# A change to a kernel

A Trainium2 kernel in raw Bass. Each change is traced through the code before it is run; then its result is given, and at the end why.

## The inputs

From the reference program:

~~~python
D_MODEL = 1024
BATCH = 1
SEQ = 256
DEPTH = 2
N_EVEN = (DEPTH + 1) // 2
N_ODD = DEPTH // 2
HEAD_DIM = 64
ATT_HEADS = D_MODEL // (2 * HEAD_DIM)
ATT_WIDTH = ATT_HEADS * HEAD_DIM
ROPE_DIM = HEAD_DIM // 4
ROPE_THETA = 500000.0
DILATED_BRANCHES = ((128, 1), (512, 4), (2048, 16))
ATT_BLOCK = 128
NEG_INF = -1e30
SSM_WIDTH = D_MODEL - ATT_WIDTH
SSM_GROUP = 16
SSM_GROUPS = SSM_WIDTH // SSM_GROUP
SSM_STATE = 64
EVEN_IN = 3 * ATT_WIDTH + SSM_WIDTH
LRU_WIDTH = D_MODEL
LRU_BLOCKS = 4
LRU_BLOCK_DIM = LRU_WIDTH // LRU_BLOCKS
CONV_WIDTH = 4
RG_C = 8.0
FFN_HIDDEN = -(-8 * D_MODEL // (3 * 256)) * 256
NORM_EPS = 1e-6
GRID_W = 64
ROPE_THETA_2 = 10000.0
Q_BLOCK = 128
EPS = 1e-6
N_MIXERS = 2
N_MEM = 256
MEM_HEADS = 4
MEM_HEAD_DIM = 128
MEM_W = MEM_HEADS * MEM_HEAD_DIM
MLA_HEADS = 8
MLA_Q_RANK = 384
MLA_KV_RANK = 256
MLA_NOPE = 128
MLA_ROPE = 64
MLA_V = 128
MLA_IN_W = MLA_Q_RANK + MLA_KV_RANK + MLA_ROPE
GQA_HEADS = 8
GQA_KV_HEADS = 2
GQA_HEAD_DIM = 128
def setup_inputs(seed=0):
    out = dict(first_inputs(seed))
    for name, value in second_inputs(seed + 1).items():
        if name != "x":
            out[name + "_2"] = value
    return out
def setup_inputs(seed=0):
    import zlib
    import numpy as np
    out = dict(_drawn_inputs(seed))
    spreads = {}
    factors = {'s5_a_re': 8.0,
     'rg_conv_b': 2.902,
     'rg_b_r': 8.0,
     'rg_b_i': 8.0,
     'mem_norm_2': 8.0,
     'norm_mix_2': 6.133,
     'memq_norm_2': 8.0,
     'memk_norm_2': 8.0,
     'mla_q_a_norm_2': 8.0,
     'mla_kv_a_norm_2': 8.0,
     'mla_q_norm_2': 8.0,
     'mla_k_norm_2': 8.0,
     'gqa_q_norm_2': 8.0,
     'gqa_k_norm_2': 8.0}
    for name, (base, spread) in spreads.items():
        noise = np.random.default_rng([zlib.crc32(name.encode()), seed]).standard_normal(out[name].shape)
        drawn = base * np.exp(spread * noise) if base else spread * noise
        out[name] = __import__('jax').numpy.asarray(drawn.astype(out[name].dtype))
    for name, factor in factors.items():
        out[name] = (out[name] * factor).astype(out[name].dtype)
    return out
~~~

## The kernel

This version passes the check below. Parts that the changes do not touch are left out, as marked.

~~~python
import numpy as np
import concourse.bass as bass
from concourse import mybir
from collections import namedtuple
from contextlib import ExitStack
F = 2816
CH = 2048
NR = 3
NW = 3
EV_OUT = (0, 2, 4, 6)
OUT0 = (0, 2, 8, 10, 4, 6)
def cut(name, lead, k0, nk, cols):
# ... lines 13 to 74 left out
def pack(inputs, order):
    out = np.zeros((len(order), 128, CH), np.float32)
# ... lines 77 to 133 left out
def rope_tables(dim):
    row = np.repeat(np.arange(4, dtype=np.float32), 64)
    col = np.tile(np.arange(64, dtype=np.float32), 4)
    ax = dim // 2
    inv = (np.float32(10000.0) ** (-np.arange(0, ax, 2, dtype=np.float32) / np.float32(ax))).astype(np.float32)
    cs, sn = [], []
    for pos in (row, col):
# ... lines 141 to 172 left out
SIGNALS = """w0 w1 w2 hi lo used
    c_c c_id c_x0 c_x1 c_p c_i c_t c_B c_C c_m c_S c_bc c_tb c_gr c_mem c_o0 c_o1
    fills half turn hthi htlo x yg sq var rs hi2 rowsq hsq
# ... lines 176 to 192 left out
def program(nc, A, PLAN, NCH):
    f32, f32r, i32 = mybir.dt.float32, mybir.dt.float32r, mybir.dt.int32
    ALU, ACT, AX = mybir.AluOpType, mybir.ActivationFunctionType, mybir.AxisListType
    MUL, ADD, SUB = ALU.mult, ALU.add, ALU.subtract
# ... lines 197 to 202 left out
    with top:
        S = Signals(*[top.enter_context(nc.semaphore("s_" + n)) for n in SIGNALS.split()])
# ... lines 205 to 208 left out
        HTh, HTl = sb("HTh", [128, 8, 256], f32r), sb("HTl", [128, 8, 256], f32r)
        with ExitStack() as sc:
# ... lines 211 to 213 left out
            CQ_, _ = sb("CQ", [128, 16, 32]), sb("YAlgap", [128, 512])
# ... lines 215 to 217 left out
        RAW = sb("RAW", [128, NR, CH])
        WH, WL = sb("WH", [128, NW, CH], f32r), sb("WL", [128, NW, CH], f32r)
# ... lines 220 to 226 left out
        PS = top.enter_context(nc.psum_tensor("PS", [128, 8, 512], f32))
        def col(name, i=0, n=1):
            return cst[:, COL[name] + i:COL[name] + i + n]
# ... lines 230 to 332 left out
        def mem_tile(i, k):
            if i:
                return HTh, HTl, k
# ... lines 336 to 342 left out
        def x_n(ed, t, half):
            return 4 * (ed - 1) + 2 * t + half + 1
        def turn_n(ed, t, j):
            return 4 * ed + 2 * t + j + 1
        def htlo_n(ed, t, k):
            return 16 * ed + 8 * t + k + 1
# ... lines 349 to 353 left out
            return dict(parts=[(QTn[:, h, :], KTn[:, h, :]), (QTp[:, h // 2, :], KPT[:, h % 2, :])],
                        v=[VV[:, kt, 128 * h:128 * h + 128] for kt in range(2)], banks=(6, 7), at=128 * (h % 4))
        HEADS2 = [mla_head(h) for h in range(4)]
        HEADS2 += [dict(parts=[(QMT[:, h, :], KM[0][:, h, :])], v=[VM[0][:, kt, 128 * h:128 * h + 128] for kt in range(2)],
                        banks=(4, 5), at=128 * h) for h in range(4)]
        HEADS2 += [mla_head(h) for h in range(4, 8)]
        HEADS3 = [dict(parts=[(QTg[:, h, :], KTg[:, h // 4, :])],
                       v=[Zg[2][:, kt, 256 + 128 * (h // 4):384 + 128 * (h // 4)] for kt in range(2)],
                       banks=((6, 7), (4, 5))[h // 4], at=128 * (h % 4)) for h in range(8)]
        HEADS3 += [dict(parts=[(QMg[:, h, :], KM[1][:, h, :])], v=[VM[1][:, kt, 128 * h:128 * h + 128] for kt in range(2)],
                        banks=(6, 7), at=128 * h) for h in range(4)]
        def pe(e):
            def mm3(out, ah, al, bh, bl, start, stop):
                e.matmul(out, ah, bh, start=start, stop=False)
                e.matmul(out, ah, bl, start=False, stop=False)
                return e.matmul(out, al, bh, start=False, stop=stop)
            def transp(out, src):
                p = src.shape[0]
                return e.transpose(out, src, ident[0:p, 0:p])
            def product(c, out, src, k, t, w, start, stop):
                hi, lo = src
                ts = slice(128 * t, 128 * t + 128)
                return mm3(out, hi[:, k, ts], lo[:, k, ts], WH[:, c % NW, w], WL[:, c % NW, w], start, stop)
            def four(b, src, jp, before=None):
                for j in range(2):
                    for t in range(2):
                        if before:
                            before(j, t)
                        o = j * 256 + t * 128
                        tk = transp(PS[:, b, o:o + 128], src[:, t, 128 * (2 * jp + j):128 * (2 * jp + j) + 128])
                return tk
            def turn(ed, t, halves=(0, 1)):
                for j in halves:
                    if ed:
                        e.wait_ge(S.x, x_n(ed, t, j))
                    for i in range(4):
                        k = 4 * j + i
                        tk = transp(PS[:, 4 + 2 * t + j, 128 * i:128 * i + 128], X[:, t, 128 * k:128 * k + 128])
# ... lines 392 to 399 stand in the diff
                return e.matmul(out, HTl[:, k, ts], WH[:, c % NW, w], start=False, stop=k == 7)
            def first_edge():
                for c in range(2):
                    for t in range(2):
                        for i in range(4):
                            k = 4 * c + i
                            if t == 0 and c == 0:
                                e.wait_ge(S.lo, i + 1)
                            elif t == 0 and i == 0:
                                e.wait_ge(S.lo1, 1)
                            elif t == 0 and i == 2:
                                e.wait_ge(S.lo, 5)
                            tk = edge_product(0, c, PS[:, t, :], t, k, slice(512 * i, 512 * i + 512))
                            if c == 0 and t == 0 and i == 0:
                                e.wait_ge(S.c_x1, 16)
                                turn(0, 1, (0,))
                            elif c == 0 and t == 1 and i == 0:
                                turn(0, 1, (1,))
                    tk.then_inc(S.used, 1)
            def edge_mm(cs, per, N, banks, ed):
                for t in range(2):
                    for k in range(8):
                        c, w = cs[k // per], slice((k % per) * N, (k % per + 1) * N)
                        if t == 0 and k % per == 0:
                            e.wait_ge(S.lo, c + 4)
                        tk = edge_product(ed, c, PS[:, banks[t], 0:N], t, k, w)
                        if t == 0 and k == WHEN[ed]:
                            turn(ed, 1, (0,))
                        elif t == 0 and k == WHEN[ed] + 1:
                            turn(ed, 1, (1,))
                        elif t and k % per == per - 1:
                            tk.then_inc(S.used, 1)
            def rows_mm(cs, per, nkt, N, src, banks, before=None, hook=None, off=0, keep=None, at=None):
                k = 0
                for ci, c in enumerate(cs):
                    e.wait_ge(S.lo, c + 4)
                    last = min(k + per, nkt) - 1
                    while k <= last:
                        for t in range(2):
                            if before:
                                before(k, t)
                            w = slice(off + (k % per) * N, off + (k % per + 1) * N)
                            hi, lo, kk = src(k) if callable(src) else (*src, k)
                            tk = product(c, PS[:, banks[t], 0:N], (hi, lo), kk, t, w, k == 0, k == nkt - 1)
                        if k == last:
                            tk.then_inc(keep or S.used, 1)
                        for fn in at[k] if at and k in at else ():
                            fn()
                        k += 1
                    if hook:
                        hook(ci)
            def wide_mm(cs, ed, src_of, before, behind=None, free0=None):
                n = len(cs)
                def next_turn():
# ... lines 454 to 464 stand in the diff
                for ci, c in enumerate(cs[:-2]):
                    e.wait_ge(S.lo, c + 4)
                    before(ci)
                    for t in range(2):
                        for k in (2 * ci, 2 * ci + 1):
                            tk = both(c, k, t)
                    tk.then_inc(S.used, 1)
                    if ci == 0 and behind:
                        behind()
                for t in range(2):
                    for i in range(4):
                        c = cs[n - 2 + i // 2]
# ... lines 477 to 483 stand in the diff
                            tk.then_inc(S.used, 1)
            def ffn(f, ed):
                cs = PLAN[FFNS[f]]
                AN = FB[f][4]
                def fold(g):
                    b = 4 + g % 2
                    if g > 1:
                        e.wait_ge(S.ylo, fold_n(f, g - 2))
                    for t in range(2):
                        e.wait_ge(S.an, gt_n(f, g, t))
                        for j in range(2):
                            o = j * 256 + t * 128
                            tk = transp(PS[:, b, o:o + 128], AN[:, g % 2, t, 128 * j:128 * j + 128])
                    tk.then_inc(S.fold, 1)
                edge_mm(cs[0:2], 4, 512, FPAIRS[0], ed)
                for g in range(1, 11):
                    def freed(k, t):
                        if k == 0 and g > 2:
                            e.wait_ge(S.an, gt_n(f, g - 3, t))
                    rows_mm(cs[2 * g:2 * g + 2], 4, 8, 512, (HTh, HTl), FPAIRS[g % 3], freed)
                    fold(g - 1)
                wide_mm(cs[22:], ed + 1, lambda k: ydst(f, k), lambda ci: e.wait_ge(S.ylo, fold_n(f, ci)), lambda: fold(10))
            def b_turn():
                e.wait_ge(S.pd, PD["AB_"])
                for ri in range(2):
                    for q in range(4):
                        tk = transp(PS[:, 6 + ri, 128 * q:128 * q + 128], AB[:, ri, 4 * q:4 * q + 4, :].rearrange("p j c -> p (j c)"))
                tk.then_inc(S.bet, 1)
            def direct_terms():
                e.wait_ge(S.pd, PD["CF"])
                e.wait_ge(S.bbe, 2)
                for q in range(4):
                    for ri in range(2):
                        for j in range(4):
                            tk = e.matmul(PS[32 * j:32 * j + 32, 6, 32 * q:32 * q + 32], BS[:, ri, 4 * q + j, :], CFo[:, ri, 4 * q + j, :],
                                          start=q == 0 and ri == 0, stop=q == 3 and ri == 1)
                tk.then_inc(S.k0p, 1)
            def b_u(q):
                if q:
                    e.wait_ge(S.bread, q)
                for half in range(2):
                    if half:
                        e.wait_ge(S.bhalf, q + 1)
                    for par, B in enumerate((BBe, BB)):
                        for ri in range(2):
                            for j in (2 * half, 2 * half + 1):
                                rows, o = slice(32 * j, 32 * j + 32), 256 * half + 128 * ri
                                tk = e.matmul(PS[:, 4 + j % 2, o:o + 128], B[rows, ri, q, :], uT[rows, q, par:256:2],
                                              start=half == 0 and par == 0 and ri == 0, stop=half == 1 and par == 1 and ri == 1)
                    tk.then_inc(S.bu if half else S.bhalf, 1)
            def c_h(q):
# ... lines 535 to 540 left out
                for j in range(4):
                    rows = slice(32 * j, 32 * j + 32)
# ... lines 543 to 552 left out
            def glu():
# ... lines 554 to 556 left out
                for k in range(4):
                    for m in range(4):
                        w = slice(512 * k + 128 * m, 512 * k + 128 * m + 128)
                        tk = mm3(PS[:, 4 + m // 2, 256 * (m % 2):256 * (m % 2) + 256], WH[:, c % NW, w], WL[:, c % NW, w],
                                 YAh[:, 8 + k, :], YAl[:, 8 + k, :], k == 0 and m % 2 == 0, k == 3 and m % 2 == 1)
                tk.then_inc(S.used, 1)
            def attention0():
                def products(h):
                    b, pr = h % 2, slice(64 * (h % 2), 64 * (h % 2) + 64)
# ... lines 566 to 679 left out
            HT = (HTh, HTl)
            e.wait_ge(S.c_id, 16)
            e.wait_ge(S.c_x0, 16)
            turn(0, 0)
# ... lines 684 to 726 left out
            wide_mm(PLAN["ev_out"], 1, lambda k: (YAh, YAl, EV_OUT[k // 2] + k % 2), ev_ready, ev_behind)
# ... lines 728 to 736 left out
            def gates(i, bks, free):
# ... lines 738 to 740 left out
                for n in range(4):
                    free(n)
                    for j in range(2):
                        for k in range(2):
                            o = 512 * n + 256 * k + 128 * j
                            tk = mm3(PS[:, bks[n], 256 * j:256 * j + 256], WH[:, c % NW, o:o + 128], WL[:, c % NW, o:o + 128],
# ... lines 747 to 776 left out
            wide_mm(PLAN["od_out"], 3, lambda k: (YAh, YAl, k), out_ready, lambda: od_turn(3))
# ... lines 778 to 866 left out
            wide_mm(PLAN["out0"], 5, lambda k: (YAh, YAl, OUT0[k // 2] + k % 2), lambda ci: e.wait_ge(S.ol, 3 + ci), lambda: finish2(8))
# ... lines 868 to 885 left out
            def pvfree3(h):
                if h == 0:
                    e.wait_ge(S.z, ZEV["g1"] + 2)
                elif h == 4:
                    e.wait_ge(S.gout, GT["g3"] + 2)
            products3, attend3, finish3 = attention_ahead(20, HEADS3, P3, PT3, Y3, ready3, fill3, pvfree3)
            edge_mm(PLAN["gqa0"], 4, 512, (0, 1), 6)
            rows_mm(PLAN["gqa2"], 4, 8, 512, HT, (2, 3))
            rows_mm(PLAN["gqa1"], 4, 8, 512, HT, (6, 7), at={3: [lambda: gain_turn(Zg[0], "g0", (4, 5))]})
            rows_mm(PLAN["gqa3"], 4, 8, 512, HT, (4, 5), g3_free,
                    at={1: [lambda: gain_turn(Zg[2], "g2", (2, 3), k_ready3, 2)], 5: [lambda: products3(0)], 6: [lambda: products3(1)]})
            attend3()
            wide_mm(PLAN["out1"], 7, lambda k: (YAh, YAl, k), lambda ci: e.wait_ge(S.ol, 9 + ci), lambda: finish3(8))
            ffn(3, 7)
        def act(e):
            n_split = [1]
            def split_hi(c, w=slice(0, CH)):
                e.activation(WH[:, c % NW, w], RAW[:, c % NR, w], ACT.Copy).then_inc(S.hi, 1)
            def feed(c, ed=0):
                while n_split[0] <= min(c + NW, NCH - 1):
                    n = n_split[0]
                    e.wait_ge((S.w0, S.w1, S.w2)[n % NR], 16 * ((n - 1) // NR + 1))
                    if n >= NW:
                        e.wait_ge(S.used, n - NW + 1)
                    if ed:
                        e.activation(WH[:, n % NW, 0:1024], RAW[:, n % NR, 0:1024], ACT.Copy).then_inc(S.hi2, 1)
                        split_hi(n, slice(1024, CH))
                    else:
                        split_hi(n)
                    n_split[0] = n + 1
            def copy(out, src, scale=1.0):
                return e.activation(out, src, ACT.Copy, scale=scale)
            GAINS = (("norm_mix_pre", 0), ("norm_ffn_pre", 0), ("norm_mix_pre", 8), ("norm_ffn_pre", 8),
                     ("norm_mix_2", 0), ("norm_ffn_2", 0), ("norm_mix_2", 8), ("norm_ffn_2", 8))
            def turn(ed, t, then=None):
                name, gi = GAINS[ed]
                ts = slice(128 * t, 128 * t + 128)
                for j in range(2):
# ... lines 924 to 931 stand in the diff
                return e.activation(out, src, ACT.Square, scale=n ** -0.5, accum_out=total)
            def row_squares(ed):
                for t in range(2):
                    if t:
                        e.wait_ge(S.rowsq, 2 * ed + 1)
                    squares(JK[:, :], X[:, t, :], 1024, st[:, 2 + t:3 + t]).then_inc(S.rowsq, 1)
            def post_squares(ed, t):
                if ed == 3 and t == 0:
                    e.wait_ge(S.hsum, HSUM["memk0"])
                if t:
                    e.wait_ge(S.sq, 2 * (ed - 1) + 1)
                squares(JK[:, :].rearrange("p (a b) -> p a b", a=2), PS[:, 2 * t:2 * t + 2, :], 1024, st[:, t:t + 1]).then_inc(S.sq, 1)
            def edge_mm(cs, ed):
                turn(ed, 1)
                feed(cs[0] - 1)
                row_squares(ed)
                feed(cs[0])
            def rows_mm(cs, hook=None, last=True):
                for ci, c in enumerate(cs):
                    if last or ci < len(cs) - 1:
                        feed(c)
                    if hook:
                        hook(ci)
            def wide_mm(cs, ed, behind=None, after=()):
                post = 1 <= ed <= 4
                for ci, c in enumerate(cs[:-2]):
                    if ci == 0 and behind:
                        behind()
                    feed(c)
                    if ci < len(after):
                        after[ci]()
                if post:
                    e.wait_ge(S.half, ed)
                    post_squares(ed, 0)
                feed(cs[-2], ed if ed < 8 else 0)
                def second(j):
                    if post and j == 0:
                        e.wait_ge(S.used, cs[-1] + 1)
                        post_squares(ed, 1)
                if ed < 8:
                    turn(ed, 0, second)
            def ffn(f, ed, beside=None):
# ... lines 974 to 984 left out
                def fold(g):
                    hi, lo, j = ydst(f, 2 * g)
                    e.wait_ge(S.fold, fold_n(f, g))
                    copy(hi[:, j:j + 2, :], pair(4 + g % 2), 0.5).then_inc(S.yhi, 1)
# ... lines 989 to 997 left out
                wide_mm(cs[22:], ed + 1, lambda: fold(10))
# ... lines 999 to 1008 left out
            def evac(banks, dst, sem, n=512, scaled=True):
                for t in range(2):
                    copy(dst[:, t, 0:n], PS[:, banks[t], 0:n], st[:, 2 + t:3 + t] if scaled else 1.0).then_inc(sem, 1)
            def gain_turn(name, dst, gain, bks, tiles=4):
                for jp in range(tiles // 2):
                    e.wait_ge(S.gturn, GT[name] + jp + 1)
                    copy(dst(2 * jp), pair(bks[jp]), gain).then_inc(S.gout, 1)
            def mem_hi(i):
                for j in range(4):
                    e.wait_ge(S.mt, 4 * i + j + 1)
                    for k in (2 * j, 2 * j + 1):
                        hi, _, kk = mem_tile(i, k)
                        tk = copy(hi[:, kk, :], PS[:, MEM_BANKS[i][j], 256 * (k % 2):256 * (k % 2) + 256], col("mem_norm_2", k))
# ... lines 1022 to 1027 left out
            def mem_k(i, bks, kz):
                for t in range(2):
                    copy(kz[:, t, :], PS[:, bks[t], :], st[:, 16 + t:17 + t]).then_inc(S.kz, 1)
            def mem_v(i, bks):
                for t in range(2):
                    copy(VM[i][:, t, :], PS[:, bks[t], :], st[:, 16 + t:17 + t]).then_inc(S.vm, 1)
# ... lines 1034 to 1037 left out
            copy(st[:, 62:64], mh[:, 0:2])
            e.wait_ge(S.c_c, 16)
            e.activation(DT, col("s5_log_dt", 0, 16), ACT.Exp).then_inc(S.pa, 1)
            e.wait_ge(S.pd, PD["R"])
            e.activation(R, R, ACT.Exp).then_inc(S.pa, 1)
            def first_split(i):
                e.wait_ge((S.w0a, S.w0b, S.w0c, S.w0d)[i], 16)
                split_hi(0, slice(512 * i, 512 * i + 512))
            turn(0, 0, lambda j: first_split(j))
            first_split(2)
            first_split(3)
            def second_split(j):
                if j == 0:
                    e.wait_ge(S.w1, 16)
                    e.activation(WH[:, 1, 0:1024], RAW[:, 1, 0:1024], ACT.Copy).then_inc(S.hi1, 1)
                    split_hi(1, slice(1024, CH))
                    n_split[0] = 2
            turn(0, 1, second_split)
            def angles(q):
# ... lines 1057 to 1062 left out
                for j in range(4):
                    tk = copy(C[:, JJ[j], :], tt[:, 0:256:2], PH[:, 4 * q + j:4 * q + j + 1])
# ... lines 1065 to 1079 left out
            def gelu():
# ... lines 1081 to 1083 left out
                copy(YAh[:, 8:12, :], yq[:, :, :]).then_inc(S.gh, 1)
            def pairs(n, dst, banks, scale=1.0):
                for jp in range(2):
                    e.wait_ge(S.uq, 2 * n + jp + 1)
                    copy(dst[:, 2 * jp:2 * jp + 2, :], pair(banks[jp]), scale).then_inc(S.pairs, 1)
# ... lines 1089 to 1121 left out
            for ri in range(2):
                copy(BBe[:, ri, :, :], PS[:, 6 + ri, :].rearrange("p (q s) -> p q s", q=4)).then_inc(S.bbe, 1)
# ... lines 1124 to 1132 left out
            copy(K0[:, :, :], PS[:, 6, 0:128].rearrange("p (q o) -> p q o", q=4)).then_inc(S.k0, 1)
# ... lines 1134 to 1151 left out
            def attn_out(n, b, i0):
                e.wait_ge(S.ytp, n)
                copy(YAh[:, i0:i0 + 2, :], pair(b)).then_inc(S.oh, 1)
            def attention0():
                for h in range(10):
# ... lines 1157 to 1164 left out
                    if 0 <= h - 1 < 8:
# ... lines 1166 to 1169 left out
                        copy(dst[:, 0:256], src[:, 0:256])
                        copy(dst[:, 384:512], src[:, 384:512]).then_inc(S.pta, 1)
# ... lines 1172 to 1175 left out
            def gated():
# ... lines 1177 to 1181 left out
                copy(YAh[:, 4:8, :], T0[:, :, :]).then_inc(S.glua, 1)
            attention0()
            wide_mm(PLAN["ev_out"], 1, lambda: attn_out(2, 7, 2), (gated,))
            def decay_rates(g):
                if g == 1:
                    e.activation(L(0), col("rg_lam", 0, 8), ACT.Abs).then_inc(S.lama, 1)
# ... lines 1188 to 1191 left out
            def od_evac(g, pr):
                for t in range(2):
                    copy(ZN[:, g % 2, t, :], PS[:, pr[t], :], st[:, 2 + t:3 + t]).then_inc(S.zo, 1)
            def od_turn(g):
                for jp in range(2):
                    i0 = (4 * g + 2 * jp) % 8
                    e.wait_ge(S.zt, 2 * g + jp + 1)
                    if g < 2:
                        copy(XB[:, i0:i0 + 2, 3:259], pair(4 + jp))
                        for i in range(2):
                            tk = e.activation(XC[:, i0 + i, :], pair(4 + jp)[:, i, :], ACT.Identity,
                                              bias=col("rg_conv_b", i0 + i), scale=col("rg_conv_w", 24 + i0 + i))
# ... lines 1204 to 1206 left out
            def conv_parts(g):
                e.wait_ge(S.conv, g + 1)
                copy(YAh[:, 4 * g:4 * g + 4, :], XC[:, 4 * g:4 * g + 4, :]).then_inc(S.cph, 1)
            def gates_tanh(i, bks, ns):
                for n in ns:
# ... lines 1212 to 1215 left out
                    hb, gi = 2 * i + n // 2, n % 2
                    for j in range(2):
                        tk = e.activation((TR, TI)[gi][:, 2 * hb + j, :], PS[:, bks[n], 256 * j:256 * j + 256], ACT.Tanh,
                                          bias=L(gi)[:, 2 * hb + j:2 * hb + j + 1], scale=0.5)
# ... lines 1220 to 1228 left out
            def gates_square(i):
                al = slice(4 * i, 4 * i + 4)
# ... lines 1231 to 1233 left out
            def gates_root(i):
                al = slice(4 * i, 4 * i + 4)
                e.wait_ge(S.b2, i + 1)
                e.activation(HS[:, al, :], HS[:, al, :], ACT.Sqrt, scale=0.25).then_inc(S.b3, 1)
            def gates_out(ns):
                for n in ns:
                    e.wait_ge(S.b8, n + 1)
                    copy(YAh[:, 2 * n:2 * n + 2, :], HS[:, 2 * n:2 * n + 2, :]).then_inc(S.b9, 1)
# ... lines 1242 to 1282 left out
            gain_turn("memk0", lambda j: KM[0][:, j:j + 2, :], col("memk_norm_2", 0), (4, 5))
# ... lines 1284 to 1295 left out
            wide_mm(PLAN["od_out"], 3, last_heads)
            ffn(1, 3)
            def c_turn(n, ks, b):
                e.wait_ge(S.ct, n)
                for i, k in enumerate(ks):
                    gain = col("mla_q_a_norm_2", k) if k < 3 else col("mla_kv_a_norm_2", k - 3)
                    tk = copy(CTh[:, k, :], PS[:, b, 256 * i:256 * i + 256], gain)
# ... lines 1303 to 1327 left out
            def fill2(h):
# ... lines 1329 to 1334 left out
                elif h == 5:
                    gain_turn("kt1", lambda j: KTn[:, 4 + j:6 + j, :], col("mla_kn"), (4, 5))
# ... lines 1337 to 1357 left out
            copy(KPT[0:64, 0, :], PS[0:64, 7, 0:256])
            copy(KPT[64:128, 1, :], PS[64:128, 7, 0:256]).then_inc(S.kpt, 1)
# ... lines 1360 to 1379 left out
            gain_turn("kt0", lambda j: KTn[:, j:j + 2, :], col("mla_kn"), (6, 7))
# ... lines 1381 to 1391 left out
            gain_turn("memk1", lambda j: KM[1][:, j:j + 2, :], col("memk_norm_2", 1), (0, 1))
# ... lines 1393 to 1401 left out
            wide_mm(PLAN["out0"], 5, lambda: attn_group(8, HEADS2, 2, 4))
            ffn(2, 5)
            edge_mm(PLAN["gqa0"], 6)
            e.wait_ge(S.rs, RSTD["row6"])
            z_evac("g0", PLAN["gqa0"][1], (0, 1), Zg[0], scaled=True)
            feed(PLAN["gqa0"][1])
            head_norm("g0", two(Zg[0]), 4, 128, "g0")
            feed(PLAN["gqa2"][0])
            z_evac("g2", PLAN["gqa2"][1], (2, 3), Zg[2], scaled=True)
            e.wait_ge(S.hsq, HSQ["g0"] + 8)
            head_norm("g2", two(Zg[2], 0, 256), 2, 128, "g2")
            feed(PLAN["gqa2"][1])
            e.wait_ge(S.gq, 2)
            gain_turn("g0", lambda j: QTg[:, j:j + 2, :], gqg[:, 1:2], (4, 5))
            feed(PLAN["gqa1"][0])
            z_evac("g1", PLAN["gqa1"][1], (6, 7), Zg[1], scaled=True)
            e.wait_ge(S.hsq, HSQ["g2"] + 4)
            head_norm("g1", two(Zg[1]), 4, 128, "g1")
            gain_turn("g2", lambda j: KTg[:, :, :], 1.0, (2, 3), 2)
            feed(PLAN["gqa1"][1])
            feed(PLAN["gqa3"][0])
            def fill3(h):
                if h == 1:
                    z_evac("g3", PLAN["gqa3"][1], (4, 5), Zg[3], scaled=True)
                elif h == 2:
                    gain_turn("g1", lambda j: QTg[:, 4 + j:6 + j, :], gqg[:, 1:2], (4, 5))
                    e.wait_ge(S.hsq, HSQ["g1"] + 8)
                    head_norm("g3", two(Zg[3]), 4, 128, "g3")
                elif h == 5:
                    gain_turn("g3", lambda j: QMg[:, j:j + 2, :], gqg[:, 0:1], (4, 5))
                elif h == 7:
                    feed(PLAN["gqa3"][1])
            attention_ahead(20, HEADS3, P3, M3, den3, fill3, (0, 4))
            wide_mm(PLAN["out1"], 7, lambda: attn_group(20, HEADS3, 2, 8))
            ffn(3, 7)
            for t in range(2):
                e.wait_ge(S.x, x_n(8, t, 1))
                e.dma_start(A["out"][128 * t:128 * t + 128, 512:1024], X[:, t, 512:1024]).then_inc(S.c_o1, 16)
            e.wait_ge(S.c_o1, 32)
        def dve(e):
            n_split = [1]
# ... lines 1443 to 1456 stand in the diff
                    return e.tensor_tensor(out, src, hi.bitcast(f32), SUB)
                return e.scalar_tensor_tensor(out, src, gain, hi.bitcast(f32), MUL, SUB)
            GAINS = (("norm_mix_pre", 0), ("norm_ffn_pre", 0), ("norm_mix_pre", 8), ("norm_ffn_pre", 8),
                     ("norm_mix_2", 0), ("norm_ffn_2", 0), ("norm_mix_2", 8), ("norm_ffn_2", 8))
            def turn(ed, t, then=None):
# ... lines 1462 to 1470 stand in the diff
            def add(ed, t):
                for hf in range(2):
                    x = X[:, t, 512 * hf:512 * hf + 512]
                    e.tensor_tensor(x, PS[:, 2 * t + hf, :], x, ADD).then_inc(S.x, 1)
            def post_gain(ed, t):
                e.wait_ge(S.sq, 2 * (ed - 1) + t + 1)
                for hf in range(2):
                    cs = slice(512 * hf, 512 * hf + 512)
                    e.tensor_tensor(YG[:, t, cs], PS[:, 2 * t + hf, :], BC[:, cs], MUL).then_inc(S.yg, 1)
            def post_add(ed, t):
                e.wait_ge(S.rs, RSTD[f"p{ed}{t}"])
                for hf in range(2):
                    x = X[:, t, 512 * hf:512 * hf + 512]
                    e.wait_ge(S.yg, 4 * (ed - 1) + 2 * t + hf + 1)
                    e.scalar_tensor_tensor(x, YG[:, t, 512 * hf:512 * hf + 512], st[:, t:t + 1], x, MUL, ADD).then_inc(S.x, 1)
            def edge_mm(cs, ed):
                turn(ed, 1)
                feed(cs[0] - 1)
                feed(cs[0])
            def rows_mm(cs, hook=None):
                for ci, c in enumerate(cs):
                    feed(c)
                    if hook:
                        hook(ci)
            def wide_mm(cs, ed, behind=None, after=()):
                for ci, c in enumerate(cs[:-2]):
                    if ci == 0 and behind:
                        behind()
# ... lines 1499 to 1517 stand in the diff
                cs = PLAN[FFNS[f]]
                TH, SG, AN = FB[f][2:]
                def gate(g):
                    p = FPAIRS[g % 3]
                    for t in range(2):
                        e.wait_ge(S.th, gt_n(f, g, t))
                        e.scalar_tensor_tensor(SG[:, g % 2, t, :], TH[:, g % 2, t, :], 1.0, PS[:, p[t], 0:256], ADD, MUL).then_inc(S.sg, 1)
                        if g > 1 and t == 0:
                            e.wait_ge(S.fold, fold_n(f, g - 2))
                        e.wait_ge(S.sg, gt_n(f, g, t))
                        e.scalar_tensor_tensor(AN[:, g % 2, t, :], PS[:, p[t], 256:512], st[:, 6 + t:7 + t], SG[:, g % 2, t, :],
                                               MUL, MUL).then_inc(S.an, 1)
                def fold(g):
                    hi, lo, j = ydst(f, 2 * g)
                    e.wait_ge(S.yhi, fold_n(f, g))
                    rest(lo[:, j:j + 2, :], pair(4 + g % 2), hi[:, j:j + 2, :], 0.5).then_inc(S.ylo, 1)
                edge_mm(cs[0:2], ed)
                e.wait_ge(S.rs, RSTD[f"row{ed}"])
                e.tensor_tensor(st[:, 6:8], st[:, 2:4], st[:, 2:4], MUL)
                e.tensor_scalar(st[:, 4:6], st[:, 2:4], 0.5, None, MUL).then_inc(S.rsx, 1)
                gate(0)
                for g in range(1, 11):
                    feed(cs[2 * g])
                    feed(cs[2 * g + 1])
                    fold(g - 1)
                    gate(g)
                    if beside:
                        beside(g)
                wide_mm(cs[22:], ed + 1, lambda: fold(10))
            def mem_lo(i):
                for j in range(4):
                    e.wait_ge(S.mhi, 4 * i + j + 1)
                    for k in (2 * j, 2 * j + 1):
                        hi, lo, kk = mem_tile(i, k)
                        rest(lo[:, kk, :], PS[:, MEM_BANKS[i][j], 256 * (k % 2):256 * (k % 2) + 256], hi[:, kk, :],
                             col("mem_norm_2", k)).then_inc(S.mlo, 1)
            def scaled(name, zs, nh, d):
                e.wait_ge(S.rs, RSTD[name])
                for n, z in enumerate(zs):
# ... lines 1557 to 1563 left out
            def reduce_2pi(x, n):
# ... lines 1565 to 1567 left out
                e.tensor_scalar(n, n, MAGIC, None, SUB).then_inc(S.pd, pd.up())
# ... lines 1569 to 1573 left out
            def first_split(i):
                e.wait_ge(S.hi, i + 1)
                split_lo(0, slice(512 * i, 512 * i + 512))
            pd = Tally()
            e.wait_ge(S.pa, PA["DT"])
            e.tensor_tensor(R, col("s5_a_re", 0, 16), DT, MUL).then_inc(S.pd, pd.up())
            e.tensor_tensor(THE, col("s5_a_im", 0, 16), DT, MUL).then_inc(S.pd, pd.up())
# ... lines 1581 to 1584 left out
            AR, AI = col("s5_a_re", 0, 16), col("s5_a_im", 0, 16)
            e.tensor_tensor(N1, AR, AR, MUL).then_inc(S.pd, pd.up())
            e.tensor_tensor(N2, AI, AI, MUL).then_inc(S.pd, pd.up())
            turn(0, 0, first_split)
            first_split(2)
            first_split(3)
            def second_split(j):
                if j == 0:
                    e.wait_ge(S.hi1, 1)
                    e.tensor_tensor(WL[:, 1, 0:1024], RAW[:, 1, 0:1024], WH[:, 1, 0:1024].bitcast(f32), SUB).then_inc(S.lo1, 1)
                    e.wait_ge(S.hi, 5)
                    split_lo(1, slice(1024, CH))
                    n_split[0] = 2
            turn(0, 1, second_split)
# ... lines 1599 to 1612 left out
            def late_b():
# ... lines 1614 to 1618 left out
                e.tensor_tensor(AB[:, 0, :, :], AB[:, 0, :, :], CT_[:, 1, :, :], SUB).then_inc(S.pd, pd.up())
                e.tensor_tensor(AB[:, 1, :, :], AB[:, 1, :, :], CT_[:, 0, :, :], ADD).then_inc(S.pd, pd.up())
            def factor():
# ... lines 1622 to 1632 left out
                e.tensor_tensor(FI, N1, N2, SUB).then_inc(S.pd, pd.up())
                e.wait_ge(S.pd, PD["v"])
                e.tensor_tensor(FI, FI, DEN, MUL).then_inc(S.pd, pd.up())
            def late_c(then):
# ... lines 1637 to 1642 left out
                e.tensor_tensor(CFo[:, 0, :, :], CFo[:, 0, :, :], CT_[:, 1, :, :], SUB).then_inc(S.pd, pd.up())
                e.scalar_tensor_tensor(CFo[:, 1, :, :], CFo[:, 1, :, :], -1.0, CT_[:, 0, :, :], MUL, SUB).then_inc(S.pd, pd.up())
            def table(q):
# ... lines 1646 to 1649 left out
                e.scalar_tensor_tensor(TN[:, :, :], Sn, MAGIC, C, SUB, SUB).then_inc(S.nr, 1)
# ... lines 1651 to 1653 left out
            def skip(q):
                two = lambda a: a.rearrange("p (t two) -> p two t", two=2)
                e.wait_ge(S.ch, q + 1)
                e.scalar_tensor_tensor(two(yq[:, q, :]), two(uT[:, q, :]), col("s5_d", q),
                                       PS[:, 7, 0:256].rearrange("p (two t) -> p two t", two=2), MUL, ADD).then_inc(S.ssm, 1)
            def rotate(q, then=None):
# ... lines 1660 to 1673 left out
                for r in range(2):
                    e.tensor_tensor(Gq[:, r, :, :], Gq[:, r, :, :], T2[:, 1 - r, :, :], SUB).then_inc(S.dv, dv.up())
# ... lines 1676 to 1725 left out
            def attention0():
# ... lines 1727 to 1736 left out
                for h in range(9):
# ... lines 1738 to 1747 left out
                    if h == 6:
                        divide(0, slice(0, 4), Y0, den0, (6, 6), (0, 256), 256, 64, 8, 4, 0)
                    elif h == 7:
                        attn_lo(1, 7, 0)
                divide(1, slice(4, 8), Y0, den0, (6, 6), (0, 256), 256, 64, 16, 8, 1)
# ... lines 1753 to 1762 left out
            wide_mm(PLAN["ev_out"], 1, lambda: attn_lo(2, 7, 2), (gated,))
# ... lines 1764 to 1778 left out
            def decay_rates(g):
# ... lines 1780 to 1787 left out
                elif g == 7:
# ... lines 1789 to 1791 left out
                    e.tensor_scalar(L(4), col("rg_lam", 0, 8), -1.0, 0.0, MUL, ALU.max).then_inc(S.dv, dv.up())
                    e.wait_ge(S.dv, dv.n)
                    e.scalar_tensor_tensor(L(3), L(3), 2.0, L(4), MUL, ADD).then_inc(S.dv, dv.up())
                elif g == 8:
# ... lines 1796 to 1798 left out
                    e.tensor_scalar(L(0), col("rg_b_r", 0, 8), 0.5, None, MUL)
                    e.tensor_scalar(L(1), col("rg_b_i", 0, 8), 0.5, None, MUL).then_inc(S.lamd, 1)
            ffn(0, 1, decay_rates)
            def conv(i):
# ... lines 1803 to 1805 left out
                for w in range(3):
                    for j in (2 * i, 2 * i + 1):
                        if w:
                            e.wait_ge(S.dv, dv.n - 1)
                        tk = e.scalar_tensor_tensor(XC[:, j, :], XB[:, j, w:w + 256], col("rg_conv_w", 8 * w + j), XC[:, j, :], MUL, ADD)
# ... lines 1811 to 1817 left out
            def gates_in(i):
                al = slice(4 * i, 4 * i + 4)
                e.wait_ge(S.tg, 4 * i + 4)
                e.scalar_tensor_tensor(TI[:, al, :], TI[:, al, :], 1.0, XC[:, al, :], ADD, MUL).then_inc(S.b4, 1)
            def gates_root(i):
                al = slice(4 * i, 4 * i + 4)
# ... lines 1824 to 1826 left out
            def gates_scan(ns):
                flat = lambda a, hs: a[:, hs, :].rearrange("p a b -> p (a b)")
                for n in ns:
                    hs = slice(2 * n, 2 * n + 2)
# ... lines 1831 to 1835 left out
            def gates_out(ns):
                for n in ns:
                    hs = slice(2 * n, 2 * n + 2)
# ... lines 1839 to 1841 left out
            def gates_lo(ns):
                for n in ns:
                    hs = slice(2 * n, 2 * n + 2)
# ... lines 1845 to 1882 left out
            wide_mm(PLAN["od_out"], 3, last_heads)
            ffn(1, 3)
            def c_lo(n, ks, b):
                e.wait_ge(S.cth, n)
                for i, k in enumerate(ks):
                    gain = col("mla_q_a_norm_2", k) if k < 3 else col("mla_kv_a_norm_2", k - 3)
# ... lines 1889 to 1930 left out
            def attention_ahead(base, heads, M, den, PT, Y, fill, at):
# ... lines 1932 to 1935 left out
                def group_divide(g):
                    n0 = 2 + 2 * ((base - 8) // 4 + g)
                    divide(0, slice(4 * g, 4 * g + 4), Y, den, heads[4 * g]["banks"], (0, 0), 512, 128, 2 * (base + 4 * g + 4),
# ... lines 1939 to 1968 left out
            e.tensor_scalar(gq[:, 0:1], col("mla_qn"), sc_mla, None, MUL)
            e.tensor_scalar(gq[:, 1:2], col("memq_norm_2", 0), sc_mem, None, MUL).then_inc(S.gq, 1)
# ... lines 1971 to 2012 left out
            wide_mm(PLAN["out0"], 5, last2)
            ffn(2, 5)
            e.tensor_scalar(gqg[:, 0:1], col("memq_norm_2", 1), sc_mem, None, MUL)
# ... lines 2016 to 2045 left out
            wide_mm(PLAN["out1"], 7, last3)
            ffn(3, 7)
        def pool(e):
# ... lines 2049 to 2087 left out
            e.tensor_scalar(angn[:, :, :], angn[:, :, :], MAGIC, None, SUB).then_inc(S.pg, 1)
            for cc, before, made in ((C1, "b2", "m1"), (C2, "a1", "m2"), (C3, "a2", "m3")):
                e.wait_ge(S.pg, PG[before])
# ... lines 2091 to 2106 left out
            e.tensor_tensor(CFe[:, 1, :, :], CFe[:, 1, :, :], CQ_[:, :, :], SUB).then_inc(S.pp, 1)
            ropes = Tally()
            e.wait_ge(S.pa, PA["rope"])
            for n, Z in enumerate((Qn, Kn)):
                for t in range(2):
# ... lines 2112 to 2122 left out
                    e.tensor_tensor(zv[:, :, 0:8], RA[:, :, 0:8], RB[:, :, 8:16], SUB).then_inc(S.ropes, ropes.up())
# ... lines 2124 to 2175 left out
        def sync(e):
            def weights(c):
                if c >= NR:
                    e.wait_ge(S.lo, c + 1)
                e.dma_start(RAW[:, c % NR, :], A["w"][c]).then_inc((S.w0, S.w1, S.w2)[c % NR], 16)
            e.dma_start(X[:, 0, :], A["x"][0:128, :]).then_inc(S.c_x0, 16)
            e.dma_start(ident[:, :], A["tab"][:, 0:128]).then_inc(S.c_id, 16)
            e.dma_start(RAW[:, 0, 0:512], A["w"][0, :, 0:512]).then_inc(S.w0a, 16)
            e.dma_start(RAW[:, 0, 512:1024], A["w"][0, :, 512:1024]).then_inc(S.w0b, 16)
            e.dma_start(RAW[:, 0, 1024:1536], A["w"][0, :, 1024:1536]).then_inc(S.w0c, 16)
            e.dma_start(RAW[:, 0, 1536:2048], A["w"][0, :, 1536:2048]).then_inc(S.w0d, 16)
# ... lines 2187 to 2194 left out
            for c in range(NR, NCH):
# ... lines 2196 to 2241 left out
~~~

## The check

Each version is built for the chip and then run in the instruction-level simulator with its race detector on. The run must end, and the outputs must be finite and agree with the reference within bounds. A version can fail by a data race, a semaphore race, a deadlock, NaN or inf, wrong values, a read of memory that it has not written, or a refusal by the build. The simulator fills memory that was never written with NaN and refuses most reads of bytes that still belong to an earlier tile.

## Change 1, to the kernel above

~~~diff
--- before.py
+++ after.py
@@ -392,8 +392,7 @@
                     tk.then_inc(S.turn, 1)
             def edge_product(ed, c, out, t, k, w):
                 ts = slice(128 * t, 128 * t + 128)
-                if k % 4 == 0:
-                    e.wait_ge(S.hthi, turn_n(ed, t, k // 4))
+                e.wait_ge(S.hthi, htlo_n(ed, t, k))
                 e.matmul(out, HTh[:, k, ts], WH[:, c % NW, w], start=k == 0, stop=False)
                 e.matmul(out, HTh[:, k, ts], WL[:, c % NW, w], start=False, stop=False)
                 e.wait_ge(S.htlo, htlo_n(ed, t, k))
@@ -454,11 +453,9 @@
                     if free0:
                         free0()
                     turn(ed, 0)
-                def both(c, k, t, between=None):
+                def both(c, k, t):
                     hi, lo, j = src_of(k)
                     for half in range(2):
-                        if half and between:
-                            between()
                         o = (k % 2) * 1024 + half * 512
                         tk = product(c, PS[:, 2 * t + half, :], (hi, lo), j, t, slice(o, o + 512), k == 0, k == 2 * n - 1)
                     return tk
@@ -477,7 +474,9 @@
                         if t == 0 and i % 2 == 0:
                             e.wait_ge(S.lo, c + 4)
                             before(n - 2 + i // 2)
-                        tk = both(c, 2 * n - 4 + i, t, next_turn if t == 1 and i == 3 and ed < 8 else None)
+                        if t == 1 and i == 3 and ed < 8:
+                            next_turn()
+                        tk = both(c, 2 * n - 4 + i, t)
                         if t == 0 and i == 3:
                             tk.then_inc(S.half, 1)
                         if t == 1 and i % 2:
@@ -924,8 +923,7 @@
                     e.wait_ge(S.turn, turn_n(ed, t, j))
                     for i in range(4):
                         k = 4 * j + i
-                        tk = copy(HTh[:, k, ts], PS[:, 4 + 2 * t + j, 128 * i:128 * i + 128], col(name, gi + k))
-                    tk.then_inc(S.hthi, 1)
+                        copy(HTh[:, k, ts], PS[:, 4 + 2 * t + j, 128 * i:128 * i + 128], col(name, gi + k)).then_inc(S.hthi, 1)
                     if then:
                         then(j)
             def squares(out, src, n, total):
@@ -1443,14 +1441,20 @@
             dv = Tally()
             def split_lo(c, w=slice(0, CH)):
                 e.tensor_tensor(WL[:, c % NW, w], RAW[:, c % NR, w], WH[:, c % NW, w].bitcast(f32), SUB).then_inc(S.lo, 1)
-            def feed(c, ed=0):
+            def feed(c):
                 while n_split[0] <= min(c + NW, NCH - 1):
                     n = n_split[0]
-                    if ed:
-                        e.wait_ge(S.hi2, ed)
-                        e.tensor_tensor(WL[:, n % NW, 0:1024], RAW[:, n % NR, 0:1024], WH[:, n % NW, 0:1024].bitcast(f32), SUB)
                     e.wait_ge(S.hi, n + 4)
-                    split_lo(n, slice(1024, CH) if ed else slice(0, CH))
+                    split_lo(n)
+                    n_split[0] = n + 1
+            def feed_half(ed, h):
+                n = n_split[0]
+                if h == 0:
+                    e.wait_ge(S.hi2, ed)
+                    e.tensor_tensor(WL[:, n % NW, 0:1024], RAW[:, n % NR, 0:1024], WH[:, n % NW, 0:1024].bitcast(f32), SUB)
+                else:
+                    e.wait_ge(S.hi, n + 4)
+                    split_lo(n, slice(1024, CH))
                     n_split[0] = n + 1
             def rest(out, src, hi, gain=None):
                 if gain is None:
@@ -1462,9 +1466,9 @@
                 name, gi = GAINS[ed]
                 ts = slice(128 * t, 128 * t + 128)
                 for j in range(2):
-                    e.wait_ge(S.hthi, turn_n(ed, t, j))
                     for i in range(4):
                         k = 4 * j + i
+                        e.wait_ge(S.hthi, htlo_n(ed, t, k))
                         rest(HTl[:, k, ts], PS[:, 4 + 2 * t + j, 128 * i:128 * i + 128], HTh[:, k, ts], col(name, gi + k)).then_inc(S.htlo, 1)
                     if then:
                         then(j)
@@ -1499,19 +1503,24 @@
                     feed(c)
                     if ci < len(after):
                         after[ci]()
+                def second(j):
+                    if j == 0:
+                        feed_half(ed, 1)
+                        if ed <= 4:
+                            post_gain(ed, 1)
                 if ed <= 4:
                     e.wait_ge(S.c_bc, 16 * ed)
                     post_gain(ed, 0)
                     post_add(ed, 0)
-                    feed(cs[-2], ed)
-                    turn(ed, 0, lambda j: post_gain(ed, 1) if j == 0 else None)
+                    feed_half(ed, 0)
+                    turn(ed, 0, second)
                     post_add(ed, 1)
                     return
                 e.wait_ge(S.half, ed)
                 add(ed, 0)
                 if ed < 8:
-                    feed(cs[-2], ed)
-                    turn(ed, 0)
+                    feed_half(ed, 0)
+                    turn(ed, 0, second)
                 e.wait_ge(S.used, cs[-1] + 1)
                 add(ed, 1)
             def ffn(f, ed, beside=None):
~~~

### Trace

1. The diff, hunk by hunk.
 - PE `edge_product`: the `S.hthi` wait changes from one per four k, value `turn_n`, to one per k, value `htlo_n`. It guards HTh reads.
 - PE `both`: the `between` hook is removed.
 - PE `wide_mm`: `next_turn()` moves ahead of the whole last product (t=1, i=3). It touches banks 4, 5 against banks 2, 3.
 - ACT `turn`: each copy PSUM -> HTh increments `S.hthi`, instead of the fourth only. Banks 4+2t+j.
 - DVE `feed` loses its `ed` case; `feed_half(ed, h)` carries the two halves of WL slot n%3 and `S.hi2`, `S.hi`, `S.lo`.
 - DVE `turn`: the `S.hthi` wait goes inside the i loop, one per k, before `rest`, which reads PSUM and HTh and writes HTl.
 - DVE `wide_mm`: `second` runs `feed_half(ed, 1)` and, for ed <= 4, `post_gain(ed, 1)` after j=0.

2. `S.hthi` counts. Old: 4 per edge, `turn_n` = 4ed+2t+j+1. New: 16 per edge, `htlo_n` = 16ed+8t+k+1. ACT runs turn(0,0), turn(0,1), then turn(1,0) and so on. Edge 0, t=0, k=0 gives 1 and k=7 gives 8; t=1, k=0 gives 9; edge 3, t=1, k=2 gives 48+8+3=59; edge 7, t=1, k=7 gives 128. Each matches the number of copies finished up to that one. The printed waiters are all converted. An unprinted waiter would only matter if it kept the old value; none can be judged here.

3. PE product of one k. It waits `S.hthi` >= `htlo_n(ed, t, k)`, then reads `HTh[:, k, ts]`; then waits `S.htlo` at the same number before `HTl[:, k, ts]`. The writers increment per k, so each operand is covered. Closed.

4. Does moving `next_turn` lock the queues? The order on PE at t=1 is i=0, 1 (`S.used` reaches cs[-2]+1), i=2, `next_turn`, i=3, `S.used` reaches cs[-1]+1. `turn(ed, 0)` needs `S.x` at `x_n(ed,0,0)` and `x_n(ed,0,1)`. For ed=1 those are 1 and 2, made by DVE `post_add(1, 0)`. That needs `S.sq` 1 from ACT `post_squares(1, 0)`, which waits `S.half` 1, incremented at t=0, i=3. None of it needs the last product. For ed=5, `add(5, 0)` waits `S.half` only. ACT `feed(cs[-2], ed)` waits `S.used` >= n-2 = cs[-2]+1, already reached. ACT `second(0)` waits cs[-1]+1, and PE reaches that after both transposed halves, which need nothing further from ACT turn j=0 beyond what the old hook needed. No cycle.
 The accumulation of banks 2 and 3 stays in order: the first k has start, the last has stop, and the transposes land in banks 4 and 5, so no bits of the open groups are cleared.

5. DVE `feed_half`. Is n right? The last `feed(c)` in `cs[:-2]` has c = cs[-3], leaving `n_split` = cs[-3]+4 = cs[-2]+3, the single chunk the old loop handled. Take cs = 10..13: feed(11) leaves 15; half 0 and half 1 handle 15 = 12+3; `n_split` becomes 16. The next `feed(cs[0]-1)`, that is feed(13), goes up to 16. Good.
 Half 0 waits `S.hi2` >= ed; ACT adds one per edge 1..7. Half 1 waits `S.hi` >= n+4, and ACT issues that split before its `turn(ed, 0)`, so DVE is not blocked behind something ACT has yet to reach.
 `S.lo` still rises once per chunk, after both halves were issued. The first half carries no increment of its own, with four `rest` operations and waits now between it and the `split_lo` that has one. ScalarE and VectorE queues are strict FIFO per the Trainium skill's TensorE page, and the pair already stood with a wait between them. PE and the RAW refill DMA wait on `S.lo`, so both get the later moment. Between the halves the turn writes HTl, disjoint from WL.
 Slot reuse: WL slot n%3 last held cs[-2]; ACT waited for its `S.used` before `S.hi2`. Closed.

6. `post_gain(ed, 1)` after half 1. It waits `S.sq` >= 2(ed-1)+2, made by ACT after `S.used` cs[-1]+1. PE reaches that with no new demand on DVE. For ed=8, DVE neither calls `feed_half` nor `turn`. Fine.

7. The PSUM side of `turn`. ACT: `copy(HTh[:, k, ts], PS[:, 4 + 2 * t + j, 128 * i:128 * i + 128], ...)`. DVE: `rest(HTl[:, k, ts], PS[:, 4 + 2 * t + j, 128 * i:128 * i + 128], HTh[:, k, ts], ...)`. Both read all 128 partitions of the same bank. What keeps the two engines off the bank at once?
 In the old code ACT incremented after i=3 and DVE waited for that, so DVE entered bank 4 only once ACT had read all four column blocks.
 In the new code, take edge 0, t=0, j=0, bank 4. ACT copy k=0 reads columns 0:128 and raises `S.hthi` to 1. ACT goes straight to copy k=1, columns 128:256 of bank 4; the only wait in that loop, `S.turn`, stands ahead of i=0. DVE waits `S.hthi` >= 1 and then reads columns 0:128 of bank 4. Nothing orders DVE's read k=0 against ACT's reads k=1, 2, 3.
 A middle trip, edge 3, t=1, j=0, bank 6: DVE passes at 48+8+1=57 while ACT reads the block of k=1. The last, edge 7, t=1, j=1, bank 7: DVE k=4 at 112+8+5=125 beside ACT k=5.

8. Is read against read harmless because the columns are disjoint? The Trainium skill's PSUM page says otherwise: ScalarE and VectorE on one bank and 32-partition quadrant at once raise the collision error, read with read included, also at disjoint columns, and colliding readers mostly get wrong data. Its rule is to guard by bank and quadrant, not by address. The partitions coincide in all four quadrants here, so no quadrant separation helps.
 Could timing keep them apart? ACT copies follow back to back and one takes over 200 ns; a VectorE read of 128 columns starts as soon as the first copy's increment is seen. Overlap is the expected schedule, and no wait forbids it.
 The other printed hand-overs respect this: `mem_hi` increments once after both blocks of a bank, `fold` after the whole pair, `c_turn` after its loop. So the surrounding code hands a bank over only when ACT is done with it.

9. PE against these banks: the next transposes into bank 5 while bank 4 is read are on another bank, as before. The waits before later reuse of banks 4..7 are partly in lines left out; the htlo increments they could rest on are unchanged.

10. Weighing. Counts, the slot split and the moved transposes all close. One fault stands: ACT and DVE reading one PSUM bank with no ordering, from the first `turn(0, 0)` on and in every edge. It would be met at the start of the run, before any value reaches an output. The residual doubt is whether a read beside a read is reported; if not, the values would be right and the version would pass. The forecast is a PSUM bank conflict.

Verdict before the run: it fails with a data race (chance of passing: 24 in 100).

### Result

The version failed with a data race.

~~~text
PsumBankConflict: PSUM bank conflict (core 0): DVE READ(PS) and the earlier Activation READ(PS) both use PSUM bank 4, partitions 0-31, and nothing orders them: the earlier instruction is Activation instruction #10 and engine DVE is only synchronized with Activation instructions through #7.
Prior Instruction I-698 : ACT Activation out=[dt.float32r@HTh_set+768:[[2048, 128], [1, 128]]] in=[dt.float32@PS_set+2432:[[4096, 128], [1, 128]], 0, dt.float32@cst_set+3:[[199, 128], [1, 1]], 0] func=ActivationFunctionType.Copy  update:S[s_hthi]++1
Current Instruction I-2451 : DVE TensorScalarPtr wait:S[s_hthi]>=1 out=[dt.float32r@HTl_set:[[2048, 128], [1, 128]]] in=[dt.float32@PS_set+2048:[[4096, 128], [1, 128]], dt.float32@cst_set:[[199, 128], [1, 1]], dt.float32@HTh_set:[[2048, 128], [1, 128]]] op0=AluOpType.mult reverse0=False op1=AluOpType.subtract reverse1=False apply_transpose=False is_tensor_scalar_addr=False is_scalar_tensor_tensor=True is_tensor_tensor_scan=False negate_second_output=False  update:S[s_htlo]++1
~~~

## Trying a fix

Step 7 found this fault. The message is its first trip: Activation #10 reads bank 4 at PS+2432, the k=3 block, while DVE, passed by `S.hthi` >= 1 and synchronized only through #7, reads PS+2048. DVE's wait must cover the bank's fourth copy.

~~~diff
--- before.py
+++ after.py
@@ -1467,7 +1467,7 @@
                 ts = slice(128 * t, 128 * t + 128)
                 for j in range(2):
+                    e.wait_ge(S.hthi, htlo_n(ed, t, 4 * j + 3))
                     for i in range(4):
                         k = 4 * j + i
-                        e.wait_ge(S.hthi, htlo_n(ed, t, k))
                         rest(HTl[:, k, ts], PS[:, 4 + 2 * t + j, 128 * i:128 * i + 128], HTh[:, k, ts], col(name, gi + k)).then_inc(S.htlo, 1)
                     if then:
~~~

DVE now enters bank 4+2t+j at 16ed+8t+4j+4, the count of ACT's fourth copy there: 4 for the first bank, 128 for the last. ACT reaches it without anything from DVE's half, so no cycle arises. PE keeps its wait per k, and the moved transposes and `feed_half` stay. The remaining risk is an unprinted waiter on `S.hthi`, or a fault behind the early stop in the moved transposes; the trace closes both on printed lines. Chance of passing: 89 in 100.

The patched version passed the check.

The run confirms that waiting for the bank's fourth copy cures the fault, though the patched version was not run on a chip. It gives up the overlap of DVE's `rest` with ACT's later copies in one bank; PE's waits per k and the per-copy increments stay. The forecast says that the trace closes the risk of an unprinted waiter; step 2 says "none can be judged here". It says the same of the moved transposes, but step 9 leaves part of the waits before the reuse of banks 4 to 7 to left-out lines. Neither `feed_half` nor the moved transposes were tested alone.

## Why change 1 failed

The Trainium skill's PSUM page gives the rule: ScalarE and VectorE need an order on one bank and quadrant, even for two reads of disjoint columns. Before the change, ACT raised `S.hthi` only after the fourth copy of a bank, which supplied that order. A chip would be harmed too: the page measures this pairing of reads as an error, mostly with wrong data. The kernel on a chip: not run.

The trace in hindsight. The forecast before the run of change 1 was right, and for the real cause. Step 7 decided it by following ACT's remaining reads of the bank, and step 8 supplied the rule on two reads.

Step 8's account of the increments in `mem_hi` and `c_turn` rested on left-out lines. Step 5 leaned on FIFO issue for the first WL half, which has no increment; the patched version keeps that split and passes. The result settles step 10's doubt: the check does report a read beside a read. The patched version also keeps the moved PE transposes and the per-copy `S.hthi` increments.

To carry over. When a hand-over between ScalarE and VectorE is made finer, from one signal per PSUM bank to one per column block, check whether the first engine still uses that bank after the signal. Accesses by two different engines to one bank and quadrant need an order, even when both are reads of disjoint columns.
